# A change to a kernel

A Trainium2 kernel in Tile. Each change is traced through the code before it is run; then its result is given, and at the end why.

## The inputs

From the reference program:

~~~python
D_MODEL = 1024
BATCH = 1
SEQ = 512
DEPTH = 2
GRID_W = 64
CTX_LEN = 256
EPS = 1e-6
D_CONV = 256
CONV_GROUPS = 4
CONV_W = 3
D_SGU = 256
SGU_HEADS = 4
SGU_HEAD_DIM = D_SGU // SGU_HEADS
SGU_CHUNK = 128
N_HEADS = 8
N_KV_HEADS = 2
HEAD_DIM = 64
Q_PER_KV = N_HEADS // N_KV_HEADS
D_ATTN = N_HEADS * HEAD_DIM
WINDOW = 128
BLOCK = 128
ROPE_THETA = 10000.0
ROPE_AXIS_DIM = HEAD_DIM // 2
ROPE_FREQS = ROPE_AXIS_DIM // 2
D_MIX = D_CONV + D_SGU + D_ATTN
CONV_END = 3 * D_CONV
SGU_END = CONV_END + 2 * D_SGU
Q_END = SGU_END + D_ATTN
K_END = Q_END + N_KV_HEADS * HEAD_DIM
D_IN = K_END + N_KV_HEADS * HEAD_DIM
N_KEYS = 128
N_EXPERTS = N_KEYS * N_KEYS
PEER_HEADS = 8
PEER_TOPK = 16
PEER_DQ = 256
PEER_DHALF = PEER_DQ // 2
EXPERT_CHUNK = 128
kernel_name = "hybrid_parallel_heads_peer_dit"
_drawn_inputs = setup_inputs
def setup_inputs(seed: int = 0) -> dict:
    key = jax.random.key(seed)
    ks = jax.random.split(key, 24)
    n = jax.random.normal
    f32 = jnp.float32
    return {
        "x": n(ks[0], (BATCH, SEQ, D_MODEL), f32),
        "c": n(ks[1], (BATCH, D_MODEL), f32),
        "ctx": n(ks[2], (BATCH, CTX_LEN, D_MODEL), f32),
        "c_ctx": n(ks[3], (D_MODEL,), f32),
        "w_ada": n(ks[4], (DEPTH, D_MODEL, 6 * D_MODEL), f32) * (0.5 * D_MODEL ** -0.5),
        "b_ada": n(ks[5], (DEPTH, 6 * D_MODEL), f32) * 0.02,
        "norm1_g": 1.0 + 0.05 * n(ks[6], (DEPTH, D_MODEL), f32),
        "norm2_g": 1.0 + 0.05 * n(ks[7], (DEPTH, D_MODEL), f32),
        "w_in": n(ks[8], (DEPTH, D_MODEL, D_IN), f32) * D_MODEL ** -0.5,
        "conv_w": n(ks[9], (DEPTH, CONV_W, D_CONV), f32) * CONV_W ** -0.5,
        "sgu_norm_g": 1.0 + 0.05 * n(ks[10], (DEPTH, D_SGU), f32),
        "sgu_w": n(ks[11], (DEPTH, SGU_HEADS, SGU_CHUNK, SGU_CHUNK), f32) * SGU_CHUNK ** -0.5,
        "sgu_b": 1.0 + 0.1 * n(ks[12], (DEPTH, SGU_HEADS, SGU_CHUNK), f32),
        "attn_sink": 0.5 * n(ks[13], (DEPTH, N_HEADS), f32),
        "mix_norm_g": 1.0 + 0.05 * n(ks[14], (DEPTH, D_MIX), f32),
        "w_out": n(ks[15], (DEPTH, D_MIX, D_MODEL), f32) * D_MIX ** -0.5,
        "peer_wq": n(ks[16], (DEPTH, D_MODEL, PEER_HEADS * PEER_DQ), f32) * D_MODEL ** -0.5,
        "peer_keys": n(ks[17], (DEPTH, PEER_HEADS, 2, N_KEYS, PEER_DHALF), f32) * PEER_DHALF ** -0.5,
        "peer_u": n(ks[18], (DEPTH, N_EXPERTS, D_MODEL), f32) * D_MODEL ** -0.5,
        "peer_v": n(ks[19], (DEPTH, N_EXPERTS, D_MODEL), f32) * 0.5,
        "final_g": 1.0 + 0.05 * n(ks[20], (D_MODEL,), f32),
    }
def setup_inputs(seed=0):
    import zlib
    import numpy as np
    out = dict(_drawn_inputs(seed))
    spreads = {}
    factors = {'sgu_norm_g': 4.586, 'sgu_b': 3.064, 'attn_sink': 8.0}
    for name, (base, spread) in spreads.items():
        noise = np.random.default_rng([zlib.crc32(name.encode()), seed]).standard_normal(out[name].shape)
        drawn = base * np.exp(spread * noise) if base else spread * noise
        out[name] = __import__('jax').numpy.asarray(drawn.astype(out[name].dtype))
    for name, factor in factors.items():
        out[name] = (out[name] * factor).astype(out[name].dtype)
    return out
~~~

## The kernel

This version passes the check below. Parts that the changes do not touch are left out, as marked.

~~~python
import math
from contextlib import ExitStack
import numpy as np
import concourse.bass as bass
import concourse.tile as tile
from concourse import mybir
from concourse._compat import with_exitstack
F32 = mybir.dt.float32
F32R = mybir.dt.float32r
BF = mybir.dt.bfloat16
F16 = mybir.dt.float16
I32 = mybir.dt.int32
U32 = mybir.dt.uint32
AF = mybir.ActivationFunctionType
ALU = mybir.AluOpType
AX = mybir.AxisListType
PSUM = bass.MemoryType.PSUM
DRAM = bass.MemoryType.DRAM
P = 128
D = 1024
K = D // P
L = 512
C = 256
NL = L // P
NCT = C // P
DEPTH = 2
EPS = 1e-6
HEADS = 8
TOPK = 16
NKEYS = 128
NEG = -1e30
RSQ_MAGIC = float(0x5F3759DF)
CAND = [TOPK // (a + 1) for a in range(TOPK)]
OFFS = [sum(CAND[:a]) for a in range(TOPK)]
NCAND = sum(CAND)
GS = 8
GPAD = 1024
RAWB = 7
NGATH = [2, 1]
GT = 16
AHEAD = [74, 50]
AHP = [26, 26]
AHT = [40, 24]
TKP = [32, 0]
TKT = [64, 0]
TKE = [0, 0]
WSC = 4096.0
SGUP = 4
PPB = [3, 3]
FR = [1, 2]
SPB = 2
PWU = [0.5, 0]
PEND = [4, 4]
ADF = [0, 2]
EARLY = [1, 1, 1]
PC_N1, PC_N2, PC_MIX, PC_SGU, PC_CONV, PC_BADA = 0, 8, 16, 24, 26, 32
PC_COLS = 80
SH1, S1, G1, SH2, S2, G2 = range(6)
@with_exitstack
def kernel_body(ctx: ExitStack, tc: tile.TileContext, a):
    nc = tc.nc
    out = a["out"]
    cpool = ctx.enter_context(tc.tile_pool(name="cpool", bufs=1))
    cur = {}
    tiny = ctx.enter_context(tc.tile_pool(name="tiny", bufs=2))
    hpool = ctx.enter_context(tc.tile_pool(name="hpool", bufs=1))
    psum = ctx.enter_context(tc.tile_pool(name="psum", bufs=2, space=PSUM))
    dram = ctx.enter_context(tc.tile_pool(name="dram", bufs=1, space=DRAM))
    uid = [0]
    def nm(s):
        uid[0] += 1
        return f"{s}_{uid[0]}"
    def T(pool, shape, dt, tag, bufs=None):
        kw = {} if bufs is None else {"bufs": bufs}
        return pool.tile(shape, dt, name=nm(tag), tag=tag, **kw)
    def ps_mm(shape=(P, 512)):
        return T(psum, list(shape), F32, "mm")
    def ps_sc(shape=(P, 1024)):
        return T(psum, list(shape), F32, "sc")
    def ps_tp(shape=(P, 512)):
        return T(psum, list(shape), F32, "tp")
    def const(name, shape, dt=F32, eng=None):
        t = cpool.tile(shape, dt, name="c_" + name)
        (eng or nc.gpsimd).dma_start(t, a[name])
        return t
    x_l = cpool.tile([P, K, L], F32, name="x_l")
    x_c = cpool.tile([P, K, C], F32, name="x_c")
    cc = const("cc", [P, K, 2], eng=nc.sync)
    comb = const("comb", [4, 2], eng=nc.sync)
    nc.gpsimd.dma_start(x_c, a["ctx"])
    for k in range(0, K, 4):
        nc.gpsimd.dma_start(x_l[:, k:k + 4], a["x"][:, k:k + 4])
    ident = const("ident", [P, P])
    pcol = cpool.tile([P, DEPTH, PC_COLS], F32, name="pcol")
# ... lines 95 to 100 left out
    mask_b = cpool.tile([P, 2, P], BF, name="mask_b")
    with tc.tile_pool(name="mload", bufs=1) as mload:
        mask_f = mload.tile([P, 2, P], F32, name="mask_f")
        nc.gpsimd.dma_start(mask_f, a["mask"])
        nc.vector.tensor_copy(mask_b, mask_f)
    ident_b = cpool.tile([P, P], BF, name="ident_b")
    nc.vector.tensor_copy(ident_b, ident)
    ident_r = cpool.tile([P, P], F32R, name="ident_r")
    nc.vector.tensor_copy(ident_r, ident)
    ones = cpool.tile([P, 2], F32, name="ones")
    nc.vector.memset(ones, 1.0)
    sil4 = cpool.tile([P, K, 4], F32, name="sil4")
    nc.vector.memset(sil4, 0.0)
    sil = sil4[:, :, 0:2]
    nc.scalar.activation(sil, cc, AF.Silu)
    cs = cpool.tile([P, K, 4], F32R, name="cs")
    nc.vector.tensor_copy(cs[:, :, 0:2], sil)
    nc.vector.tensor_tensor(cs[:, :, 2:4], sil, cs[:, :, 0:2].bitcast(F32), op=ALU.subtract)
    mods = cpool.tile([P, DEPTH, 48, 2], F32, name="mods")
    modA = cpool.tile([P, DEPTH, 2, K, 2], F32, name="modA")
    def mcol(l, part, k, s):
        return mods[:, l, part * K + k, s:s + 1]
    def load_split(src, shape=(P, K, P)):
        raw = T(cur["raw"], list(shape), F32, "raw")
        nc.sync.dma_start(raw, src)
        hi = T(cur["raw"], list(shape), F32R, "whi", bufs=cur["wb"])
        lo = T(cur["raw"], list(shape), F32R, "wlo", bufs=cur["wb"])
        nc.scalar.activation(hi, raw, AF.Copy)
        nc.vector.tensor_tensor(lo, raw, hi.bitcast(F32), op=ALU.subtract)
        return hi, lo
    def ada_q(st, l, part, hf, q):
        if q == 0:
            st["ps"] = ps_sc([4, 1024])[:, 0:512]
        ps = st["ps"]
        src = a["w_ada"][l, 2 * part + hf, q]
        if l == 0 and part in (SH1, S1) and q % 2 == 0:
            raw = T(cur["raw"], [P, 2, 512], F32, "raw")
            nc.sync.dma_start(raw, src)
            ops = [(sil4, raw)]
        else:
            ops = [(cs, w) for w in load_split(src, (P, 2, 512))]
        for j, (c_, w) in enumerate(ops):
            for kk in range(2):
                nc.tensor.matmul(ps, c_[:, 2 * q + kk], w[:, kk], start=(q == 0 and kk == 0 and j == 0),
                                 stop=(q == 3 and kk == 1 and j == len(ops) - 1))
        if q == 3:
            ada_fin(ps, l, part, hf)
    def ada_fin(ps, l, part, hf):
        row = T(tiny, [4, 512], F32, "ada_r")
        nc.scalar.activation(row, ps, AF.Copy)
        pc = ps_tp([P, 4, 2])
        for q in range(4):
            nc.tensor.matmul(pc[:, q], row[:, q * P:(q + 1) * P], comb, start=True, stop=True)
        k0 = part * K + 4 * hf
        nc.vector.tensor_tensor(mods[:, l, k0:k0 + 4, :], pc,
                                pcol[:, l, PC_BADA + k0:PC_BADA + k0 + 4].unsqueeze(2).to_broadcast([P, 4, 2]),
                                op=ALU.add)
        if part in (S1, S2):
            j = 0 if part == S1 else 1
            g = pcol[:, l, (PC_N1, PC_N2)[j] + 4 * hf:(PC_N1, PC_N2)[j] + 4 * hf + 4]
            nc.vector.scalar_tensor_tensor(modA[:, l, j, 4 * hf:4 * hf + 4, :], mods[:, l, k0:k0 + 4, :], 1.0,
                                           g.unsqueeze(2).to_broadcast([P, 4, 2]), op0=ALU.add, op1=ALU.mult)
    def ada(l, parts):
        steps = []
        for p in parts:
            for hf in range(2):
                st = {}
                steps += [(lambda st=st, p=p, hf=hf, q=q: ada_q(st, l, p, hf, q)) for q in range(4)]
        return steps
    def ada_rows(l, j, hf):
        ns = 2 - l
        raw = T(cur["raw"], [P, 2, 512], F32, "raw")
        nc.sync.dma_start(raw, a["w_adt"][l, hf, j])
        if j == 0:
            cur["cb"] = T(cur["cbp"], [P, ns, 512], F32, "cb", bufs=1)
            nc.sync.dma_start(cur["cb"], a["cb"][:, hf, :ns])
            nc.scalar.activation(cur["cb"], cur["cb"], AF.Silu)
        for b in range(2):
            for s in range(ns):
                t = T(cur["np"], [P, 512], F32, "xr", bufs=cur["nb"])
                nc.vector.scalar_tensor_tensor(t, raw[:, b], 1.0, cur["cb"][:, s], op0=ALU.mult, op1=ALU.mult,
                                               accum_out=cur["acc"][:, hf, 2 * j + b, s:s + 1])
        if hf == 1 and j % 4 == 3:
            part = 2 + j // 4
            k0, j0 = part * K, (part - 2) * K
            m = mods[:, l, k0:k0 + K, :ns]
            nc.vector.tensor_tensor(m, cur["acc"][:, 0, j0:j0 + K, :ns], cur["acc"][:, 1, j0:j0 + K, :ns], op=ALU.add)
            nc.vector.tensor_tensor(m, m, pcol[:, l, PC_BADA + k0:PC_BADA + k0 + K].unsqueeze(2).to_broadcast([P, K, ns]),
                                    op=ALU.add)
# ... lines 190 to 193 left out
    def rsqrt(dst, src, inv_n, n):
# ... lines 195 to 198 left out
        nc.vector.tensor_scalar(v, src, inv_n, EPS, op0=ALU.mult, op1=ALU.add)
        nc.vector.tensor_scalar(i1, v.bitcast(I32), 1, None, op0=ALU.logical_shift_right)
        nc.vector.tensor_scalar(i2, i1, -1.0, RSQ_MAGIC, op0=ALU.mult, op1=ALU.add)
        y = i2.bitcast(F32)
        for it in range(3):
            o = dst if it == 2 else T(tiny, [P, n], F32, "rq_y")
            nc.vector.scalar_tensor_tensor(t, y, -0.5, y, op0=ALU.mult, op1=ALU.mult)
            nc.vector.tensor_tensor(t, t, v, op=ALU.mult)
            nc.vector.scalar_tensor_tensor(o, t, 1.5, y, op0=ALU.add, op1=ALU.mult)
            y = o
    def bcast_rows(dst, rstd_col, nt):
        for it in range(nt):
            nc.tensor.matmul(dst[:, it * P:(it + 1) * P], rstd_col(it).to_broadcast([P, P]), ident,
                             start=True, stop=True)
    def stat(st, acc, k, sl, tmp):
        xk = st["x"][:, k, sl]
        if k == 0:
            nc.scalar.activation(acc, xk, AF.Square)
        else:
            sq = tmp()
            nc.scalar.activation(sq, xk, AF.Square)
            nc.vector.tensor_tensor(acc, acc, sq, op=ALU.add)
    def stat_end(st, acc, t0, nt):
        ps = ps_tp([P, nt, 2])
        for it in range(nt):
            nc.tensor.matmul(ps[:, it], acc[:, it * P:(it + 1) * P], ones, start=True, stop=True)
        if st.get("rstd") is None:
            st["rstd"] = T(tiny, [P, st["nt"]], F32, "rstd_" + st["n"])
        rsqrt(st["rstd"][:, t0:t0 + nt], ps[:, :, 0], 1.0 / D, nt)
    def rows(st):
        rb = ps_mm([P, st["T"]])
        rstd, st["rstd"] = st["rstd"], None
        bcast_rows(rb, lambda it: rstd[:, it:it + 1], st["nt"])
        return rb
    def xr_tile(T_):
        return T(cur["np"], [P, 512], F32, "xr", bufs=cur["nb"])[:, :T_]
    def norm_split(st, l, j, pre=None):
        n, T_, s = st["n"], st["T"], st["m"]
        rb = rows(st) if pre is None else None
        hi = T(st["hp"], [P, K, T_], F32R, "hi_" + n)
        lo = T(st["hp"], [P, K, T_], F32R, "lo_" + n)
        for k in range(K):
            A = modA[:, l, j, k, s:s + 1]
            B = mcol(l, SH1 if j == 0 else SH2, k, s)
            if pre is None:
                xr = xr_tile(T_)
                nc.vector.scalar_tensor_tensor(xr, st["x"][:, k], A, rb, op0=ALU.mult, op1=ALU.mult)
            else:
                xr = pre[:, k]
            nc.scalar.activation(hi[:, k], xr, AF.Identity, bias=B)
            nc.vector.scalar_tensor_tensor(lo[:, k], xr, B, hi[:, k].bitcast(F32), op0=ALU.add, op1=ALU.subtract)
        return hi, lo
    def norm_pre(st, dst):
        acc = dst[:, 0]
        for k in range(K):
            stat(st, acc, k, slice(0, st["T"]), lambda: xr_tile(st["T"]))
        stat_end(st, acc, 0, st["nt"])
    def norm_xr(st, l, dst):
        rb = rows(st)
        for k in range(K):
            nc.vector.scalar_tensor_tensor(dst[:, k], st["x"][:, k], modA[:, l, 0, k, st["m"]:st["m"] + 1], rb,
                                           op0=ALU.mult, op1=ALU.mult)
    def proj(w, h):
        (whi, wlo), (hhi, hlo) = w, h
        T_ = hhi.shape[2]
        ps = ps_mm([P, T_])
        for k in range(K):
            nc.tensor.matmul(ps, whi[:, k], hhi[:, k], start=(k == 0), stop=False)
            nc.tensor.matmul(ps, whi[:, k], hlo[:, k], start=False, stop=False)
            nc.tensor.matmul(ps, wlo[:, k], hhi[:, k], start=False, stop=(k == K - 1))
        return ps
    def proj_tok(src, h):
        hhi, hlo = h
        nt = hhi.shape[2] // P
        ps = ps_sc([P, nt, 256])
        for it in range(nt):
# ... lines 275 to 285 left out
    def layer(l):
        last = l == DEPTH - 1
        los = ExitStack()
        G = {}
        H2 = []
        gp = los.enter_context(tc.tile_pool(name=nm("gpool"), bufs=1))
        G["p"] = gp
        G["E"] = gp.tile([P, NGATH[l], P], I32, name=nm("E"))
        G["WC"] = gp.tile([P, NGATH[l], P], F32, name=nm("WC"))
        for it in range(NGATH[l]):
            G["ht", it] = T(gp, [P, D], F32, f"ht{it}")
            G["dots", it] = gp.tile([P, P], F32, name=nm("dots"))
            G["wg", it] = gp.tile([P, P], F32, name=nm("wg"))
            G["dst", it] = (x_c, 1, it) if not last else (x_l, 0, NL - NGATH[l] + it)
        def to_tok(h, g0, t0, n):
            hi, lo = h
            for it in range(n):
                sl = slice((t0 + it) * P, (t0 + it + 1) * P)
                for hf in range(2):
                    ps = ps_tp()
                    for k in range(4):
                        k_ = 4 * hf + k
                        nc.tensor.matmul(ps[:, k * P:(k + 1) * P], hi[:, k_, sl], ident_r, start=True, stop=False)
                        nc.tensor.matmul(ps[:, k * P:(k + 1) * P], lo[:, k_, sl], ident_r, start=False, stop=True)
                    nc.scalar.activation(G["ht", g0 + it][:, hf * 512:(hf + 1) * 512], ps, AF.Copy)
        def picks(II, JJ, W, sl):
            nc.vector.scalar_tensor_tensor(G["E"], II[:, sl].rearrange("p t h k -> p t (h k)"), float(NKEYS),
                                           JJ[:, sl].rearrange("p t h k -> p t (h k)"), op0=ALU.mult, op1=ALU.add)
            nc.vector.tensor_copy(G["WC"], W[:, sl].rearrange("p t h k -> p t (h k)"))
        G["to_tok"], G["picks"] = to_tok, picks
        with ExitStack() as es:
            rawp = es.enter_context(tc.tile_pool(name=nm("raw"), bufs=4 + l))
            cur.update(raw=rawp, wb=2 + l)
            mp = es.enter_context(tc.tile_pool(name=nm("mix"), bufs=1))
            wk = es.enter_context(tc.tile_pool(name=nm("mixw"), bufs=2))
            cmix = ExitStack()
            cp = cmix.enter_context(tc.tile_pool(name=nm("cmix"), bufs=1))
# ... lines 323 to 326 left out
            if last:
                q0 = mp.tile([P, 3, L], F32R, name=nm("q0"))
            q, kk, vt, y, vz, ks, qsp, qs_ = {}, {}, {}, {}, {}, {}, {}, {}
            for st in both:
                n, T_, nt = st["n"], st["T"], st["nt"]
                ks[n] = [mp.tile([P, T_], F32R, name=nm("ks")) for _ in range(2)]
                vt[n] = mp.tile([P, nt, P], F32, name=nm("vt"))
            for st in full:
                n, T_, nt = st["n"], st["T"], st["nt"]
                pool = mp if n == "l" else cp
                q[n] = pool.tile([P, 4, T_], F32, name=nm("q"))
                y[n] = pool.tile([P, K, T_], F32, name=nm("y"))
                vz[n] = pool.tile([P, nt, 256], F32, name=nm("vz"))
            H = {}
# ... lines 341 to 354 left out
            cos = mp.tile([P, L], F32, name=nm("cos"))
            nc.sync.dma_start(cos, a["cos"])
            sin = mp.tile([P, L], F32, name=nm("sin"))
            nc.sync.dma_start(sin, a["sin"])
            sguw = mp.tile([P, 4, P], F32, name=nm("sguw"))
            nc.sync.dma_start(sguw, a["sgu_w"][l])
            sgub = mp.tile([P, 2, P], F32, name=nm("sgub"))
            nc.sync.dma_start(sgub, a["sgu_b"][l])
            def rope(dst, ps):
                xs = T(wk, [P, 640], F32, "pt")[:, :L]
                nc.scalar.activation(xs, ps, AF.Copy)
                pr = ps_tp([P, L])
                nc.tensor.matmul(pr, rot, xs, start=True, stop=True)
                t1 = T(wk, [P, 640], F32, "pp", bufs=PPB[l])[:, :L]
                nc.vector.tensor_tensor(t1, pr, sin, op=ALU.mult)
                nc.vector.tensor_tensor(dst, xs, cos, op=ALU.mult)
                nc.vector.tensor_tensor(dst, dst, t1, op=ALU.add)
# ... lines 372 to 407 left out
            def do_conv(st, b, ps):
                n, T_ = st["n"], st["T"]
                z = T(wk, [P, 640], F32, "pp", bufs=PPB[l])[:, :T_ + 2]
                nc.vector.memset(z[:, 0:1], 0.0)
                nc.vector.memset(z[:, T_ + 1:T_ + 2], 0.0)
                nc.vector.tensor_tensor(z[:, 1:T_ + 1], y[n][:, 2 + b], ps, op=ALU.mult)
                w = [pcol[:, l, PC_CONV + 2 * j + b:PC_CONV + 2 * j + b + 1] for j in range(3)]
                t = T(wk, [P, 640], F32, "pp", bufs=PPB[l])[:, :T_]
                nc.vector.tensor_scalar(t, z[:, 0:T_], w[0], None, op0=ALU.mult)
                nc.vector.scalar_tensor_tensor(t, z[:, 1:T_ + 1], w[1], t, op0=ALU.mult, op1=ALU.add)
                nc.vector.scalar_tensor_tensor(t, z[:, 2:T_ + 2], w[2], t, op0=ALU.mult, op1=ALU.add)
                nc.vector.tensor_tensor(y[n][:, b], t, y[n][:, b], op=ALU.mult)
# ... lines 420 to 447 left out
            def split_k(n):
                for s in range(2):
                    r, o = slice(s * 64, (s + 1) * 64), slice((1 - s) * 64, (2 - s) * 64)
                    t = ks[n][s]
                    nc.scalar.activation(t[r], kk[n][r], AF.Copy)
                    nc.vector.tensor_tensor(t[o], kk[n][r], t[r].bitcast(F32), op=ALU.subtract)
            def split_q(st_, m):
                n, T_ = st_["n"], st_["T"]
                if last and m == 0:
                    A, B = q0[:, 0:2], q0[:, 2]
                else:
                    if n not in qs_:
                        qs_[n] = [T(st_["hp"], [P, K, T_], F32R, s + n) for s in ("hi_", "lo_")]
                    A, B = qs_[n][0][:, 2 * m:2 * m + 2], qs_[n][1][:, m]
                A = [A[:, 0], A[:, 1]]
# ... lines 463 to 540 left out
            def group_norm(st, ks, acc):
                n, T_, nt = st["n"], st["T"], st["nt"]
                ps = ps_tp([P, nt, 2])
                for it in range(nt):
                    nc.tensor.matmul(ps[:, it], acc[:, it * P:(it + 1) * P], ones, start=True, stop=True)
                rstd = T(tiny, [P, nt], F32, "rstdg_" + n)
                rsqrt(rstd, ps[:, :, 0], 1.0 / (P * len(ks)), nt)
                rb = ps_mm([P, T_])
                bcast_rows(rb, lambda it: rstd[:, it:it + 1], nt)
                for k in ks:
                    xr = y[n][:, k]
                    nc.vector.tensor_tensor(xr, xr, rb, op=ALU.mult)
            def merge_split(st, ks_):
                n, T_ = st["n"], st["T"]
                if ks_[0] == 0:
                    st["Y"] = [T(st["hp"], [P, K, T_], F32R, s + n) for s in ("hi_", "lo_")]
                hi, lo = st["Y"]
                for k in ks_:
                    xr = y[n][:, k]
                    gc = pcol[:, l, PC_MIX + k:PC_MIX + k + 1]
                    nc.scalar.activation(hi[:, k], xr, AF.Copy, scale=gc)
                    nc.vector.scalar_tensor_tensor(lo[:, k], xr, gc, hi[:, k].bitcast(F32), op0=ALU.mult,
                                                   op1=ALU.subtract)
            def merge_start(st):
                n, T_, y_ = st["n"], st["T"], y[st["n"]]
                sq = vz[n].rearrange("p n c -> p (n c)")
                for ks in ([0, 1], [2, 3]):
                    for j, k in enumerate(ks):
                        nc.scalar.activation(sq[:, j * T_:(j + 1) * T_], y_[:, k], AF.Square)
                    nc.vector.tensor_tensor(sq[:, :T_], sq[:, :T_], sq[:, T_:2 * T_], op=ALU.add)
                    group_norm(st, ks, sq[:, :T_])
            def merge_stat(st, m):
                n = st["n"]
                nc.scalar.activation(q[n][:, m], y[n][:, 4 + m], AF.Square)
                if m:
                    nc.vector.tensor_tensor(q[n][:, 0], q[n][:, 0], q[n][:, m], op=ALU.add)
                if m == 3:
                    merge_split(st, [0, 1, 2, 3])
                    group_norm(st, [4, 5, 6, 7], q[n][:, 0])
                    merge_split(st, [4, 5, 6, 7])
            def w_out(st, b):
                ps = proj(load_split(a["w_out"][l, b]), st["Y"])
                xk = st["x"][:, b]
                nc.vector.scalar_tensor_tensor(xk, ps, mcol(l, G1, b, st["m"]), xk, op0=ALU.mult, op1=ALU.add)
                acc = y[st["n"]][:, 0]
                stat(st, acc, b, slice(0, st["T"]), lambda: xr_tile(st["T"]))
                if b == K - 1:
                    stat_end(st, acc, 0, st["nt"])
            cur["cbp"] = mp if last else cp
            cur["acc"] = cur["cbp"].tile([P, 2, 32, 2], F32, name=nm("ada_a"))
            fillers = [(lambda j=j, hf=hf: ada_rows(l, j, hf)) for hf in range(2) for j in range(16)]
            if not last:
                more = ada(1, [SH1, S1])
                fillers = [f for i in range(16) for f in fillers[2 * i:2 * i + 2] + more[i:i + 1]]
            def fill(n):
                for _ in range(min(n, len(fillers))):
                    fillers.pop(0)()
            if last:
                fill(ADF[0])
            for i, blk in enumerate((15, 14, 10, 11, 12, 13, 0, 2, 4, 1, 3, 5, 8, 6, 7)):
                sts = both if blk >= 14 else full
                if blk == 8:
                    w = [load_split(a["w_sv"][l, q], (P, 4, 256)) for q in range(2)]
                else:
                    w = first if blk == 15 else load_split(a["w_in"][l, blk])
                for st in sts:
                    put(st, blk, w)
                    fill((ADF[1] if last else FR[st is st_l]) if blk != 8 else 0)
            fill(99)
            fillers += [(lambda m=m, n_=n_: do_attn(st_l, n_, m)) for m in range(4) for n_ in range(NL)]
            fillers.insert(SGUP if last else 0, lambda: do_sgu(st_l))
            fillers += [(lambda b=b: w_out(st_l, b)) for b in range(K)]
            fillers += [lambda: H2.append(norm_split(st_l, l, 1))]
            if not last:
                do_sgu(st_c)
# ... lines 616 to 624 left out
                with ExitStack() as ct:
                    tp_ = ct.enter_context(tc.tile_pool(name=nm("ctopk"), bufs=1))
# ... lines 627 to 630 left out
                    W, II, JJ = [tp_.tile([P, NCT, HEADS, TOPK], F32, name=nm("wij")) for _ in range(3)]
                    topk(l, st_c, hc, W, II, JJ, tp_, 1, lambda hp: fill(1), EARLY[0])
                    picks(II, JJ, W, slice(0, NCT))
            fill(99)
# ... lines 635 to 638 left out
    def topk(l, st, h_, W, II, JJ, pool, nb, hook, early):
        n, T_, nt = st["n"], st["T"], st["nt"]
        SV = pool.tile([P, nt, HEADS, 2, TOPK], F32, name=nm("SV"))
        SIF = pool.tile([P, nt, HEADS, 2, TOPK], F32, name=nm("SIF"))
        FV = pool.tile([P, nt, HEADS, TOPK], F32, name=nm("FV"))
        N1 = TOPK - 1
        def top16(src, w, vals, idx):
            rep = T(pool, [P, P], F32, "rep", bufs=2)[:, :w]
            nc.vector.max(vals[:, 0:8], src)
            nc.vector.match_replace(rep, vals[:, 0:8], src, NEG)
            nc.vector.max(vals[:, 8:16], rep)
            nc.vector.max_index(idx[:, 0:8], vals[:, 0:8], src)
            nc.vector.max_index(idx[:, 8:16], vals[:, 8:16], rep)
        def t3(tag, dt=F32):
            return T(pool, [P, nt, TOPK], dt, tag, bufs=2)
        def head_top(h):
            cand = T(pool, [P, nt, NCAND], F32, "cand", bufs=2)
            for a0, a1 in ((0, 1), (1, 2), (2, 3), (3, 4), (4, 5), (5, 8), (8, 16)):
                c = CAND[a0]
# ... lines 658 to 666 left out
            nc.vector.tensor_copy(fif, fi)
            dif = T(pool, [P, 2, nt, N1], F32, "dif", bufs=2)
            for p in range(2):
                nc.vector.tensor_tensor(dif[:, p], SIF[:, :, h, p, 1:], SIF[:, :, h, p, :N1], op=ALU.subtract)
            nc.vector.scalar_tensor_tensor(dif[:, 0], dif[:, 0], 64.0, offc[:, 1:2, 1:].to_broadcast([P, nt, N1]),
                                           op0=ALU.mult, op1=ALU.add)
            ge = T(pool, [P, nt, TOPK, N1], F32, "ge", bufs=1)
            sh = [P, nt, TOPK, N1]
            def stair(x, thr, d, res):
                nc.vector.tensor_tensor(ge, x.unsqueeze(3).to_broadcast(sh),
                                        thr.unsqueeze(1).unsqueeze(1).to_broadcast(sh), op=ALU.is_ge)
                nc.vector.tensor_tensor(ge, ge, d.unsqueeze(2).to_broadcast(sh), op=ALU.mult)
                nc.vector.tensor_reduce(res, ge, axis=AX.X, op=ALU.add)
# ... lines 680 to 683 left out
            oi = t3("oi", I32)
            nc.vector.tensor_scalar(oi, xi, 63, None, op0=ALU.bitwise_and)
            of = t3("of")
            nc.vector.tensor_copy(of, oi)
            nc.vector.tensor_tensor(xs, xs, of, op=ALU.subtract)
            nc.vector.scalar_tensor_tensor(II[:, :, h], xs, 1.0 / 64,
                                           SIF[:, :, h, 0, 0:1].to_broadcast([P, nt, TOPK]), op0=ALU.mult, op1=ALU.add)
            nc.vector.tensor_tensor(of, fif, of, op=ALU.subtract)
            stair(of, iota[:, 1:TOPK], dif[:, 1], xs)
            nc.vector.tensor_tensor(JJ[:, :, h], xs, SIF[:, :, h, 1, 0:1].to_broadcast([P, nt, TOPK]), op=ALU.add)
        for hp in range(2 * HEADS):
            h, p = divmod(hp, 2)
            key = T(pool, [P, P], F32, "key", bufs=1 + nb)
            nc.sync.dma_start(key, a["keys"][l, hp])
            ps = proj(load_split(a["wq"][l, hp]), h_)
            qT = T(pool, [P, T_], F32, "qT", bufs=1 + nb)
            nc.scalar.activation(qT, ps, AF.Copy)
            pt = ps_tp([P, nt, P])
            for it in range(nt):
                nc.tensor.matmul(pt[:, it], qT[:, it * P:(it + 1) * P], key, start=True, stop=True)
            ss = T(pool, [P, nt, P], F32, "ss", bufs=1 + nb)
            nc.scalar.activation(ss, pt, AF.Copy)
            if early:
                hook(hp)
            si = T(pool, [P, nt, TOPK], U32, "si", bufs=2)
            for it in range(nt):
                top16(ss[:, it], P, SV[:, it, h, p], si[:, it])
            nc.vector.tensor_copy(SIF[:, :, h, p], si)
            if p == 1:
                head_top(h)
            if not early:
                hook(hp)
        nc.vector.tensor_tensor(W, FV, FV[:, :, :, 0:1].to_broadcast([P, nt, HEADS, TOPK]), op=ALU.subtract)
        nc.scalar.activation(W, W, AF.Exp)
        sm = T(tiny, [P, nt, HEADS], F32, "g_sm")
# ... lines 719 to 721 left out
    gd = dram.tile([P, L * NKEYS + GPAD], F32, name="gd")
    gv = gd[:, :L * NKEYS].rearrange("p (b i t) -> p b i t", i=NKEYS, t=GT)
    ad = dram.tile([max(AHEAD), P, L], F32, name="ad")
    def peer(l, last, G, h_):
        e0 = l * NKEYS * NKEYS
        with ExitStack() as es:
            cur["raw"] = es.enter_context(tc.tile_pool(name=nm("raw"), bufs=RAWB))
            cur["wb"] = 3
            ng_ = NGATH[l]
            TD = L - ng_ * P if last else L
            td = TD // P
            order = {}
            for i in range(NKEYS):
                if (i + 1) * AHEAD[l] // NKEYS > i * AHEAD[l] // NKEYS:
                    order[i] = len(order)
            spilled = sorted(order)
            def u_phase(i):
                ps = proj(load_split(a["u_t"][l, i]), (h_[0][:, :, :TD], h_[1][:, :, :TD]))
                t = T(cur["st"], [P, L], F32, "a")[:, :TD]
                nc.scalar.activation(t, ps, AF.Gelu_apprx_tanh)
                if i in order:
                    nc.sync.dma_start(ad[order[i], :, :TD], t)
                    return None
                return t
            jobs = []
            def gather(tab, it, k):
                g = T(cur["raw"], [P, D], F32, "raw")
                nc.gpsimd.indirect_dma_start(out=g, out_offset=None, in_=tab, in_offset=bass.IndirectOffsetOnAxis(
                    ap=G["E"][:, it, k:k + 1], axis=0), element_offset=e0 * D)
                return g
            def u_job(it, k):
                g = gather(a["u_n"], it, k)
                nc.vector.scalar_tensor_tensor(g, g, 1.0, G["ht", it], op0=ALU.mult, op1=ALU.mult,
                                               accum_out=G["dots", it][:, k:k + 1])
                if k == P - 1:
                    nc.scalar.activation(G["wg", it], G["dots", it], AF.Gelu_apprx_tanh)
                    nc.vector.tensor_tensor(G["wg", it], G["wg", it], G["WC"][:, it], op=ALU.mult)
            def v_job(it, k):
                g = gather(a["v_n"], it, k)
                if k == 0:
                    G["acc", it] = T(G["p"], [P, D], F32, f"ht{it}")
                    nc.vector.tensor_scalar(G["acc", it], g, G["wg", it][:, k:k + 1], None, op0=ALU.mult)
                else:
                    nc.vector.scalar_tensor_tensor(G["acc", it], g, G["wg", it][:, k:k + 1], G["acc", it], op0=ALU.mult,
                                                   op1=ALU.add)
                if k == P - 1:
                    xd, ms, ct = G["dst", it]
                    for hf in range(2):
                        ps = ps_tp()
                        for q in range(4):
                            kk = 4 * hf + q
                            nc.tensor.transpose(ps[:, q * P:(q + 1) * P], G["acc", it][:, kk * P:(kk + 1) * P], ident)
                        for q in range(4):
                            kk = 4 * hf + q
                            xk = xd[:, kk, ct * P:(ct + 1) * P]
                            nc.vector.scalar_tensor_tensor(xk, ps[:, q * P:(q + 1) * P], mcol(l, G2, kk, ms), xk,
                                                           op0=ALU.mult, op1=ALU.add)
                    st = st_l if last else st_c
                    acc = T(cur["st"], [P, L], F32, "a")[:, :P]
                    for kk in range(K):
                        stat(st, acc, kk, slice(ct * P, (ct + 1) * P),
                             lambda: T(cur["st"], [P, L], F32, "a")[:, :P])
                    stat_end(st, acc, ct, 1)
            for it in range(ng_):
                jobs += [(u_job, it, k) for k in range(P)]
            for it in range(ng_):
                jobs += [(v_job, it, k) for k in range(P)]
            done = [0]
            def tick(n):
                for f, it, k in jobs[done[0]:done[0] + max(n, 0)]:
                    f(it, k)
                    done[0] += 1
            nxt = [0]
            def upto(nu, nt):
                while nxt[0] < min(nu, AHEAD[l]):
                    u_phase(spilled[nxt[0]])
                    nxt[0] += 1
                tick(nt - done[0])
            gtp = es.enter_context(tc.tile_pool(name=nm("gtp"), bufs=1))
            def gt_tile():
                return T(gtp, [P, L // GT, GS, GT], F32, "gt", bufs=1)
            gt = gt_tile()
            with ExitStack() as es1:
                mid = es1.enter_context(tc.tile_pool(name=nm("mid"), bufs=1))
                cur["st"] = es1.enter_context(tc.tile_pool(name=nm("spill"), bufs=SPB))
                W, II, JJ = [mid.tile([P, NL, HEADS, TOPK], F32, name=nm("wij")) for _ in range(3)]
                def hook(hp):
                    upto(AHP[l] * (hp + 1) // (2 * HEADS), TKP[l] * (hp + 1) // (2 * HEADS))
                with ExitStack() as es2:
                    tp_ = es2.enter_context(tc.tile_pool(name=nm("topk"), bufs=1))
# ... lines 812 to 816 left out
                with ExitStack() as es2:
                    tw = es2.enter_context(tc.tile_pool(name=nm("gw"), bufs=2))
                    iota16 = T(tw, [P, P, GT], F16, "iota16", bufs=1)
                    nc.vector.tensor_copy(iota16, iota.unsqueeze(2).to_broadcast([P, P, GT]))
                    for it in range(td):
                        pt = ps_tp([P, 3, P])
                        for j, src in enumerate((II, JJ, W)):
                            nc.tensor.transpose(pt[:, j], src[:, it].rearrange("p h k -> p (h k)"), ident)
                        ij = T(tw, [P, 2, P], F16, "ij")
                        nc.scalar.activation(ij, pt[:, 0:2], AF.Copy)
                        wt = T(tw, [P, P], F32, "wt")
                        nc.scalar.activation(wt, pt[:, 2], AF.Copy, scale=WSC)
                        wh = T(tw, [P, 2, P], F16, "wh")
                        nc.scalar.activation(wh[:, 0], wt, AF.Copy)
                        nc.vector.tensor_tensor(wh[:, 1], wt, wh[:, 0], op=ALU.subtract)
                        for tb in range(P // GT):
                            sl = slice(tb * GT, (tb + 1) * GT)
                            sh = [P, P, GT]
                            def bc(x):
                                return x.unsqueeze(1).to_broadcast(sh)
                            oj = T(tw, sh, F16, "oj")
                            oi = T(tw, sh, F16, "oi", bufs=1)
# ... lines 839 to 841 left out
                            for q in range(2):
                                o = T(tw, sh, F16, f"wo{q}")
                                nc.vector.tensor_tensor(o, oi, bc(wh[:, q, sl]), op=ALU.mult)
                                wo.append(o)
                            gs = T(tw, [P, NKEYS, GT], F32, "gs")
                            for t4 in range(0, GT, 4):
                                ps = ps_sc([P, 2, 512])[:, 0].rearrange("p (t i) -> p t i", t=4)
                                for u in range(4):
                                    t = t4 + u
                                    for q in range(2):
                                        nc.tensor.matmul(ps[:, u], oj[:, :, t], wo[q][:, :, t], start=(q == 0),
                                                         stop=(q == 1))
                                nc.scalar.activation(gs[:, :, t4:t4 + 4].rearrange("p i t -> p t i"), ps, AF.Copy,
                                                     scale=1.0 / WSC)
                            nc.sync.dma_start(gv[:, it * (P // GT) + tb], gs)
                            nc.scalar.activation(gt[:, it * (P // GT) + tb], gs[:, 0:GS], AF.Copy)
                            ntb = td * (P // GT)
                            j = it * (P // GT) + tb + 1
                            upto(AHP[l] + AHT[l] * j // ntb, TKP[l] + TKT[l] * min(j, ntb - TKE[l]) // (ntb - TKE[l]))
                    upto(NKEYS, 0)
            with ExitStack() as es2:
                vp = es2.enter_context(tc.tile_pool(name=nm("vp"), bufs=2))
                cur["st"] = es2.enter_context(tc.tile_pool(name=nm("stash"), bufs=4))
                ng = NKEYS // GS
                nstep = (NKEYS - AHEAD[l]) * PWU[l] + NKEYS - PEND[l]
                rest = len(jobs) - done[0]
                step = [0]
                def pace(w):
                    step[0] += w
                    tick(max(0, min(rest, int(rest * step[0] / nstep)) - (rest - (len(jobs) - done[0]))))
                for g in range(ng):
                    ws = [None] * GS
                    if g:
                        gt = gt_tile()
                        nc.sync.dma_start(gt[:, :TD // GT], gv[:, :TD // GT, g * GS:(g + 1) * GS, :])
                    for c in range(GS):
                        i = g * GS + c
                        if i in order:
                            A = T(cur["st"], [P, L], F32, "a")[:, :TD]
                            nc.sync.dma_start(A, ad[order[i], :, :TD])
                        else:
                            A = u_phase(i)
                        v3 = A.rearrange("p (b t) -> p b t", t=GT)
                        nc.vector.tensor_tensor(v3, v3, gt[:, :TD // GT, c, :], op=ALU.mult)
                        hi = T(vp, [P, L], F32R, "ahi", bufs=GS + 2)[:, :TD]
                        lo = T(vp, [P, L], F32R, "alo", bufs=GS + 2)[:, :TD]
                        nc.scalar.activation(hi, A, AF.Copy)
                        nc.vector.tensor_tensor(lo, A, hi.bitcast(F32), op=ALU.subtract)
                        ws[c] = (hi, lo)
                        if i not in order:
                            pace(PWU[l])
                    for db in range(K):
                        vh, vl = load_split(a["v_b"][l, g, db], (P, GS, P))
                        ps = ps_sc([P, 2, 512])[:, 0, :TD]
                        for c in range(GS):
                            wh, wl = ws[c]
                            nc.tensor.matmul(ps, vh[:, c], wh, start=(c == 0), stop=False)
                            nc.tensor.matmul(ps, vh[:, c], wl, start=False, stop=False)
                            nc.tensor.matmul(ps, vl[:, c], wh, start=False, stop=(c == GS - 1))
                        nc.vector.scalar_tensor_tensor(x_l[:, db, :TD], ps, mcol(l, G2, db, 0), x_l[:, db, :TD], op0=ALU.mult,
                                                       op1=ALU.add)
                        if g == ng - 1:
                            if db == 0:
                                acc = gt_tile().rearrange("p b c t -> p (b c t)")[:, :TD]
                            stat(st_l, acc, db, slice(0, TD), lambda: T(cur["st"], [P, L], F32, "a")[:, :TD])
                            if db == K - 1:
                                stat_end(st_l, acc, 0, td)
                        pace(1)
    for l in range(DEPTH):
        layer(l)
    o = T(hpool, [P, K, L], F32, "hi_l")
    rb = rows(st_l)
    for k in range(K):
        nc.vector.scalar_tensor_tensor(o[:, k], x_l[:, k], fg[:, k:k + 1], rb, op0=ALU.mult, op1=ALU.mult)
        nc.sync.dma_start(out[:, k], o[:, k])
def _heads_perm():
    idx = []
    for m in range(4):
        for h in (m, m + 4):
            idx += list(range(h * 64, (h + 1) * 64))
    return np.array(idx)
def _consts():
    f = np.float32
    rows = L // 64
    row = np.repeat(np.arange(rows), 64).astype(f)
    col = np.tile(np.arange(64), rows).astype(f)
    inv = np.power(f(10000.0), -np.arange(16, dtype=f) / f(16)).astype(f)
    ar = row[:, None] * inv[None, :]
    ac = col[:, None] * inv[None, :]
    ang = np.concatenate([ar, ar, ac, ac], axis=-1).astype(f)
    cos = np.tile(np.cos(ang).astype(f).T, (2, 1))
    sin = np.tile(np.sin(ang).astype(f).T, (2, 1))
# ... lines 934 to 939 left out
    mask = np.zeros((P, 2, P), f)
    mask[:, 0][i[None, :] < i[:, None]] = NEG
    mask[:, 1][i[None, :] > i[:, None]] = NEG
    offc = np.zeros((P, 2, TOPK), f)
    offc[:, 0] = np.array(OFFS, f)
    offc[:, 1, 1:] = np.diff(np.array(OFFS, f))
    return {
        "ident": np.eye(P, dtype=f), "rot": rot, "cos": cos, "sin": sin, "mask": mask,
        "iota": np.broadcast_to(i.astype(f), (P, P)), "offc": offc,
        "comb": np.concatenate([np.eye(2, dtype=f), np.eye(2, dtype=f)], axis=0),
    }
def _blocks(w, nb):
    d = w.shape[0]
    return w.reshape(d, K, P, nb, P).transpose(0, 3, 2, 1, 4)
def _cols(v):
    return v.reshape(v.shape[0], -1, P).transpose(2, 0, 1)
def _layout(inp):
    n = {k: np.asarray(v) for k, v in inp.items()}
# ... lines 958 to 972 left out
    r["u_t"] = n["peer_u"].reshape(DEPTH, NKEYS, P, K, P).transpose(0, 1, 4, 3, 2)
    r["u_n"] = n["peer_u"].reshape(DEPTH * NKEYS * NKEYS, D)
    r["v_b"] = n["peer_v"].reshape(DEPTH, NKEYS // GS, GS, P, K, P).transpose(0, 1, 4, 3, 2, 5)
    r["v_n"] = n["peer_v"].reshape(DEPTH * NKEYS * NKEYS, D)
    mg = np.concatenate([n["mix_norm_g"][:, :512], n["mix_norm_g"][:, 512:][:, hp]], axis=1)
    conv = n["conv_w"].reshape(DEPTH, 3, 2, P).transpose(3, 0, 1, 2).reshape(P, DEPTH, 6)
# ... lines 979 to 982 left out
    b = n["sgu_b"].reshape(DEPTH, 2, 2, 1, P)
    r["sgu_b"] = np.broadcast_to(b, (DEPTH, 2, 2, 64, P)).transpose(0, 2, 3, 1, 4).reshape(DEPTH, P, 2, P)
    r["sink"] = np.broadcast_to(n["attn_sink"][None], (P, DEPTH, HEADS))
    r.update(_consts())
    return {k: np.ascontiguousarray(v) for k, v in r.items()}
def kernel(**inputs):
    import concourse.bacc as _bacc
    import concourse.tile as _tile
    from concourse.bass_utils import run_bass_kernel_spmd as _run
    nc = _bacc.Bacc("TRN2", target_bir_lowering=False, num_devices=1)
    arrays, args = {}, {}
    for name, arr in _layout(inputs).items():
        arrays[f"in_{name}_dram"] = arr
        args[name] = nc.dram_tensor(f"in_{name}_dram", arr.shape, mybir.dt.from_np(arr.dtype), kind="ExternalInput").ap()
    args["out"] = nc.dram_tensor("out_0_dram", (P, K, L), F32, kind="ExternalOutput").ap()
    with _tile.TileContext(nc) as tc:
        kernel_body(tc, args)
    r = _run(nc, [arrays], core_ids=[0])
    o = np.asarray(r.results[0]["out_0_dram"])
    return np.ascontiguousarray(o.transpose(2, 1, 0).reshape(1, L, D))
~~~

## The check

Each version is built for the chip and then run in the instruction-level simulator with its race detector on. The run must end, and the outputs must be finite and agree with the reference within bounds. A version can fail by a data race, a semaphore race, a deadlock, NaN or inf, wrong values, a read of memory that it has not written, or a refusal by the build. The simulator fills memory that was never written with NaN and refuses most reads of bytes that still belong to an earlier tile. Tile gives a tile its slot at its first write; tiles of one tag take their slots in the order in which the code first writes them, while other ready work may be reordered; a deadlock over slots is found when the kernel is built.

## Change 1, to the kernel above

~~~diff
--- before.py
+++ after.py
@@ -36,23 +36,28 @@
 GS = 8
 GPAD = 1024
 RAWB = 7
+RXB = 2
+STB = 5
+LAG = [0, 0]
 NGATH = [2, 1]
 GT = 16
-AHEAD = [74, 50]
-AHP = [26, 26]
-AHT = [40, 24]
-TKP = [32, 0]
-TKT = [64, 0]
+AHEAD = [74, 62]
+AHP = [16, 20]
+AHT = [54, 36]
+TKP = [16, 0]
+TKT = [104, 0]
 TKE = [0, 0]
 WSC = 4096.0
 SGUP = 4
 PPB = [3, 3]
 FR = [1, 2]
 SPB = 2
-PWU = [0.5, 0]
+PWU = [2, 2]
 PEND = [4, 4]
 ADF = [0, 2]
 EARLY = [1, 1, 1]
+ABUF = [10, 10]
+EXC = [{6: (0, 1)}, {6: (0, 1)}]
 PC_N1, PC_N2, PC_MIX, PC_SGU, PC_CONV, PC_BADA = 0, 8, 16, 24, 26, 32
 PC_COLS = 80
 SH1, S1, G1, SH2, S2, G2 = range(6)
@@ -120,8 +125,13 @@
     modA = cpool.tile([P, DEPTH, 2, K, 2], F32, name="modA")
     def mcol(l, part, k, s):
         return mods[:, l, part * K + k, s:s + 1]
+    def raw_tile(shape):
+        ring[0] += 1
+        pool = cur["rx"] if cur.get("rx") and ring[0] % (RAWB + RXB) >= RAWB else cur["raw"]
+        return T(pool, list(shape), F32, "raw")
+    ring = [0]
     def load_split(src, shape=(P, K, P)):
-        raw = T(cur["raw"], list(shape), F32, "raw")
+        raw = raw_tile(shape)
         nc.sync.dma_start(raw, src)
         hi = T(cur["raw"], list(shape), F32R, "whi", bufs=cur["wb"])
         lo = T(cur["raw"], list(shape), F32R, "wlo", bufs=cur["wb"])
@@ -745,19 +755,17 @@
                 return t
             jobs = []
             def gather(tab, it, k):
-                g = T(cur["raw"], [P, D], F32, "raw")
+                g = raw_tile([P, D])
                 nc.gpsimd.indirect_dma_start(out=g, out_offset=None, in_=tab, in_offset=bass.IndirectOffsetOnAxis(
                     ap=G["E"][:, it, k:k + 1], axis=0), element_offset=e0 * D)
                 return g
-            def u_job(it, k):
-                g = gather(a["u_n"], it, k)
+            def u_job(it, k, g):
                 nc.vector.scalar_tensor_tensor(g, g, 1.0, G["ht", it], op0=ALU.mult, op1=ALU.mult,
                                                accum_out=G["dots", it][:, k:k + 1])
                 if k == P - 1:
                     nc.scalar.activation(G["wg", it], G["dots", it], AF.Gelu_apprx_tanh)
                     nc.vector.tensor_tensor(G["wg", it], G["wg", it], G["WC"][:, it], op=ALU.mult)
-            def v_job(it, k):
-                g = gather(a["v_n"], it, k)
+            def v_job(it, k, g):
                 if k == 0:
                     G["acc", it] = T(G["p"], [P, D], F32, f"ht{it}")
                     nc.vector.tensor_scalar(G["acc", it], g, G["wg", it][:, k:k + 1], None, op0=ALU.mult)
@@ -787,10 +795,14 @@
             for it in range(ng_):
                 jobs += [(v_job, it, k) for k in range(P)]
             done = [0]
+            late = []
             def tick(n):
                 for f, it, k in jobs[done[0]:done[0] + max(n, 0)]:
-                    f(it, k)
+                    late.append((f, it, k, gather(a["u_n"] if f is u_job else a["v_n"], it, k)))
                     done[0] += 1
+                    while len(late) > (LAG[l] if done[0] < len(jobs) else 0):
+                        j = late.pop(0)
+                        j[0](*j[1:])
             nxt = [0]
             def upto(nu, nt):
                 while nxt[0] < min(nu, AHEAD[l]):
@@ -861,7 +873,11 @@
                     upto(NKEYS, 0)
             with ExitStack() as es2:
                 vp = es2.enter_context(tc.tile_pool(name=nm("vp"), bufs=2))
-                cur["st"] = es2.enter_context(tc.tile_pool(name=nm("stash"), bufs=4))
+                cur["st"] = es2.enter_context(tc.tile_pool(name=nm("stash"), bufs=STB))
+                if RXB:
+                    cur["rx"] = es2.enter_context(tc.tile_pool(name=nm("rx"), bufs=RXB))
+                    es2.callback(lambda: cur.pop("rx"))
+                    ring[0] = -1
                 ng = NKEYS // GS
                 nstep = (NKEYS - AHEAD[l]) * PWU[l] + NKEYS - PEND[l]
                 rest = len(jobs) - done[0]
@@ -869,27 +885,32 @@
                 def pace(w):
                     step[0] += w
                     tick(max(0, min(rest, int(rest * step[0] / nstep)) - (rest - (len(jobs) - done[0]))))
-                for g in range(ng):
-                    ws = [None] * GS
-                    if g:
+                ready = {}
+                def prep(g, c):
+                    nonlocal gt
+                    if g and c == 0:
                         gt = gt_tile()
                         nc.sync.dma_start(gt[:, :TD // GT], gv[:, :TD // GT, g * GS:(g + 1) * GS, :])
+                    i = g * GS + c
+                    if i in order:
+                        A = T(cur["st"], [P, L], F32, "a")[:, :TD]
+                        nc.sync.dma_start(A, ad[order[i], :, :TD])
+                    else:
+                        A = u_phase(i)
+                    v3 = A.rearrange("p (b t) -> p b t", t=GT)
+                    nc.vector.tensor_tensor(v3, v3, gt[:, :TD // GT, c, :], op=ALU.mult)
+                    hi = T(vp, [P, L], F32R, "ahi", bufs=ABUF[l])[:, :TD]
+                    lo = T(vp, [P, L], F32R, "alo", bufs=ABUF[l])[:, :TD]
+                    nc.scalar.activation(hi, A, AF.Copy)
+                    nc.vector.tensor_tensor(lo, A, hi.bitcast(F32), op=ALU.subtract)
+                    ready[g, c] = (hi, lo)
+                    if i not in order:
+                        pace(PWU[l])
+                for g in range(ng):
                     for c in range(GS):
-                        i = g * GS + c
-                        if i in order:
-                            A = T(cur["st"], [P, L], F32, "a")[:, :TD]
-                            nc.sync.dma_start(A, ad[order[i], :, :TD])
-                        else:
-                            A = u_phase(i)
-                        v3 = A.rearrange("p (b t) -> p b t", t=GT)
-                        nc.vector.tensor_tensor(v3, v3, gt[:, :TD // GT, c, :], op=ALU.mult)
-                        hi = T(vp, [P, L], F32R, "ahi", bufs=GS + 2)[:, :TD]
-                        lo = T(vp, [P, L], F32R, "alo", bufs=GS + 2)[:, :TD]
-                        nc.scalar.activation(hi, A, AF.Copy)
-                        nc.vector.tensor_tensor(lo, A, hi.bitcast(F32), op=ALU.subtract)
-                        ws[c] = (hi, lo)
-                        if i not in order:
-                            pace(PWU[l])
+                        if (g, c) not in ready:
+                            prep(g, c)
+                    ws = [ready.pop((g, c)) for c in range(GS)]
                     for db in range(K):
                         vh, vl = load_split(a["v_b"][l, g, db], (P, GS, P))
                         ps = ps_sc([P, 2, 512])[:, 0, :TD]
@@ -907,6 +928,9 @@
                             if db == K - 1:
                                 stat_end(st_l, acc, 0, td)
                         pace(1)
+                        if g < ng - 1:
+                            for c in EXC[l].get(db, ()):
+                                prep(g + 1, c)
     for l in range(DEPTH):
         layer(l)
     o = T(hpool, [P, K, L], F32, "hi_l")
@@ -995,7 +1019,7 @@
         arrays[f"in_{name}_dram"] = arr
         args[name] = nc.dram_tensor(f"in_{name}_dram", arr.shape, mybir.dt.from_np(arr.dtype), kind="ExternalInput").ap()
     args["out"] = nc.dram_tensor("out_0_dram", (P, K, L), F32, kind="ExternalOutput").ap()
-    with _tile.TileContext(nc) as tc:
+    with _tile.TileContext(nc, schedule_with_timeline_sim=True) as tc:
         kernel_body(tc, args)
     r = _run(nc, [arrays], core_ids=[0])
     o = np.asarray(r.results[0]["out_0_dram"])
~~~

### Trace

1. Hunks in order.
 - Constants: new `RXB=2`, `STB=5`, `LAG=[0,0]`, `ABUF=[10,10]`, `EXC`; altered `AHEAD`, `AHP`, `AHT`, `TKP`, `TKT`, `PWU`.
 - `raw_tile` and `ring`: tag "raw" is taken from `cur["raw"]` or `cur["rx"]`; `load_split` uses it.
 - `gather` uses `raw_tile`; `u_job` and `v_job` receive `g` as an argument.
 - `tick`: gathers first, puts the job in `late`, then pops.
 - Stash pool 4 → 5; new pool "rx" with 2 slots, removed from `cur` by a callback; `ring[0] = -1`.
 - The body of the c loop becomes `prep(g, c)`, with results in `ready`; after db 6, `prep(g + 1, 0)` and `prep(g + 1, 1)` run early.
 - `TileContext(nc, schedule_with_timeline_sim=True)`.

2. Names. `ring = [0]` comes after `def raw_tile` but before any call, and `ring[0] += 1` is an item assignment, so no nonlocal is needed. `peer` does `ring[0] = -1` on the same list. `nonlocal gt` in `prep` binds to `gt = gt_tile()` in `peer`, an enclosing function. `u_job` and `v_job` are closures of `peer`, visible to `tick`. All names resolve.

3. Does the new scheduling of constants leave `ad` or `order` inconsistent? `order` gains one entry whenever `(i+1)*AHEAD//128` rises, so exactly 74 and 62 entries. `ad` has `max(AHEAD)` = 74 rows, so every index fits. Layer 0 reaches 16+54 = 70 u phases in the mid stage, layer 1 20+36 = 56; `upto(NKEYS, 0)` completes 74 and 62, because it is bounded by `min(nu, AHEAD[l])`. Its `tick(0 - done)` is negative and clipped by `max(n, 0)`. Every row of `ad` that is read later has been written by then.

4. Jobs. Layer 0 has 256 u jobs and 256 v jobs. The mid stage reaches 16+104 = 120, all u jobs, so no v job sees the spill pool. `rest` = 392. `nstep` = (128-74)*2 + 124 = 232, while the full weight is 54*2 + 128 = 236. The weight 232 is reached after db 3 of the last group, where 392*232/232 gives 392, so all jobs run. Layer 1: `rest` = 256, `nstep` = 66*2+124 = 256, full weight 260; again finished at db 3. No job is dropped.

5. `tick`. With `LAG` 0 the loop `while len(late) > 0` pops immediately after each append, so each trip is gather then job, as before. Table choice: `a["u_n"] if f is u_job else a["v_n"]` matches the old per-function gathers. At most one gathered tile waits, so the ring of raw slots is not held by `late`. `late` is empty after every tick.

6. Raw ring. After `ring[0] = -1`, counts 0..6 go to `cur["raw"]`, 7 and 8 to `cur["rx"]`, 9 to raw again. Every raw user is 4096 bytes a partition: (8,128), (2,512), (4,256) and [P, 1024] in fp32. Could a raw tile be lost to a closed pool? The callback is registered after the pool is entered, so ExitStack runs `cur.pop("rx")` first and the pool closes next. Outside this block `cur.get("rx")` is None and raw goes to `cur["raw"]`. `whi` and `wlo` stay in `cur["raw"]` with `wb` = 3.

7. Space in the last stage. Above the parts common to both stages (raw, gtp, gpool, hpool, constants), the new total is ahi 10*2 KiB + alo 10*2 KiB + stash 5*2 KiB + rx 2*4 KiB = 59,392 bytes. The earlier stage that already fits has mid 3*2048 = 6144, spill 2*2048 = 4096, and gw: iota16 4096, ij 1024, wt 1024, wh 1024, oj 8192, oi 4096, wo0 and wo1 16384, gs 16384, which is 52,224. Together 62,464 bytes. Those pools are closed before vp opens, so the later peak is lower than one already allocated, and that stage itself is not enlarged by the diff.

8. `ahi`/`alo` slots. `ABUF` is 10, equal to the old `GS + 2`. Group 0 preps eight tiles: slots 1..8. After db 6 `prep(1,0)` and `prep(1,1)` take 9 and 10, while the eight tiles of group 0 still await the db 7 matmuls. Would an eleventh be asked for before db 7? `EXC` has only key 6 with (0, 1), so the next request is `prep(1,2)`, after db 7 in the code; it reuses the slot of (0,0), released by the c = 0 matmuls of db 7. Middle trip, g = 7: two tiles already prepared, `(g, c) not in ready` skips c = 0 and 1, six more make eight, then two early ones make ten. Last, g = 15: `g < ng - 1` is false, no early prep. Exactly full, never over.

9. The single `gt` slot. `prep(g+1, 0)` calls `gt_tile()` and DMAs into it at db 6 of group g. All readers of the old gt are the eight multiplications in the preps of group g, issued before that db loop. The DMA waits for their release, and nothing in db 7 reads gt. `prep(g+1, 1..7)` read the rebound `gt`. In group 15 `acc = gt_tile()` at db 0 follows all eight preps, and no later prep wants gt. For group 0, c = 0 keeps the gt filled by the mid stage because `if g and c == 0` is false.
 Slice g*8..g*8+7 of `gv` is the right one for `gt[..., c, :]` with c the same local index, and `i = g * GS + c`.

10. Stash "a". In `prep`, A is written by DMA or `u_phase`, multiplied, then read by the ACT copy and the subtraction, and only then `pace` runs. So a final `v_job` inside it holds acc plus a rotating square, 2 of 5 slots. The stat tiles at the last group come and go before `pace(1)`. No tile waits on a later one.

11. PSUM. An early prep at db 6 may run `u_phase`, which takes "mm", while v accumulations use "sc". The db 6 group has its `stop` and evacuation already in the code, and db 7 starts on another "sc" tile. The banks are "sc" 2*2, "mm" 2, "tp" 2, eight in all. The PSUM rule in the Trainium skill that two accumulation groups open at once in a bank × quadrant cannot both use `first_mm` is not touched: live tiles have separate banks.

12. Statistics. In layer 1 the last `v_job` at db 3 runs `stat_end(st_l, acc, 3, 1)` and the main path at db 7 runs `stat_end(st_l, acc, 0, 3)`. The first creates `st["rstd"]`, the second fills columns 0..2 of the same tile. `rows` reads it after both. x_l columns 384..511 (v job) and 0..383 (main) are disjoint.

13. The `schedule_with_timeline_sim` argument changes the order chosen; its acceptance by the builder is not visible here. Since each slot's release precedes the next use of its tag in the code, the oldest unfinished instruction can always proceed under code-order first writes. Engine operands are unchanged: gathers still cast nothing and run from gpsimd, as the Trainium skill requires for indirect DMA.

14. Weighing. No fault found. The riskiest access is the early gt reload together with the ten ahi/alo tiles; it is closed by `EXC` being only `{6: (0, 1)}` with `ABUF` 10, and by all gt readers of group g preceding its db loop. The residual doubt is the scheduler argument. The version is expected to pass.

Verdict before the run: it passes the check (chance of passing: 88 in 100).

### Result

The version passed the check.

## Why change 1 passed

A near version read memory that it had not written, or went out of bounds:

~~~text
RuntimeError: Attempt to read data for sbuf tensor gt_2523_12607 (id: 1995) accessed memory that's potentially conflicting with
  - gt_1327_5783 (line 75, id: 1055)
~~~

From that version to this one (the hunks that bear on the fault; 9 others are left out):

~~~diff
--- before.py
+++ after.py
@@ -870,25 +886,30 @@
                     step[0] += w
                     tick(max(0, min(rest, int(rest * step[0] / nstep)) - (rest - (len(jobs) - done[0]))))
+                ready = {}
+                def prep(g, c):
+                    nonlocal gt
+                    if g and c == 0:
+                        gt = gt_tile()
+                        nc.sync.dma_start(gt[:, :TD // GT], gv[:, :TD // GT, g * GS:(g + 1) * GS, :])
+                    i = g * GS + c
+                    if i in order:
+                        A = T(cur["st"], [P, L], F32, "a")[:, :TD]
+                        nc.sync.dma_start(A, ad[order[i], :, :TD])
+                    else:
+                        A = u_phase(i)
+                    v3 = A.rearrange("p (b t) -> p b t", t=GT)
+                    nc.vector.tensor_tensor(v3, v3, gt[:, :TD // GT, c, :], op=ALU.mult)
+                    hi = T(vp, [P, L], F32R, "ahi", bufs=ABUF[l])[:, :TD]
+                    lo = T(vp, [P, L], F32R, "alo", bufs=ABUF[l])[:, :TD]
+                    nc.scalar.activation(hi, A, AF.Copy)
+                    nc.vector.tensor_tensor(lo, A, hi.bitcast(F32), op=ALU.subtract)
+                    ready[g, c] = (hi, lo)
+                    if i not in order:
+                        pace(PWU[l])
                 for g in range(ng):
-                    ws = [None] * GS
-                    if g:
-                        gt = gt_tile()
-                        nc.sync.dma_start(gt[:, :2], gv[:, :2, g * GS:(g + 1) * GS, :])
                     for c in range(GS):
-                        i = g * GS + c
-                        if i in order:
-                            A = T(cur["st"], [P, L], F32, "a")[:, :TD]
-                            nc.sync.dma_start(A, ad[order[i], :, :TD])
-                        else:
-                            A = u_phase(i)
-                        v3 = A.rearrange("p (b t) -> p b t", t=GT)
-                        nc.vector.tensor_tensor(v3, v3, gt[:, :TD // GT, c, :], op=ALU.mult)
-                        hi = T(vp, [P, L], F32R, "ahi", bufs=GS + 2)[:, :TD]
-                        lo = T(vp, [P, L], F32R, "alo", bufs=GS + 2)[:, :TD]
-                        nc.scalar.activation(hi, A, AF.Copy)
-                        nc.vector.tensor_tensor(lo, A, hi.bitcast(F32), op=ALU.subtract)
-                        ws[c] = (hi, lo)
-                        if i not in order:
-                            pace(PWU[l])
+                        if (g, c) not in ready:
+                            prep(g, c)
+                    ws = [ready.pop((g, c)) for c in range(GS)]
                     for db in range(K):
                         vh, vl = load_split(a["v_b"][l, g, db], (P, GS, P))
~~~

The easiest place to break is the single-slot reload of `gt`. `gt_tile()` has `bufs=1`, so each new group's tile reuses the bytes of the group before. In `prep`, `nc.sync.dma_start(gt[:, :TD // GT], gv[:, :TD // GT, g * GS:(g + 1) * GS, :])` fills 32 blocks of 16 tokens in layer 0 (TD = 512) and 24 in layer 1 (TD = 384). The multiply reads exactly `gt[:, :TD // GT, c, :]`, so write and read extents match.

The near version loaded only `gt[:, :2]` and read `:TD // GT`. Blocks 2 onward were never written under the new tile and still belonged to its predecessor in the slot. The message names the pair: a read of `gt_2523_12607` conflicting with `gt_1327_5783`. That this is the first reload, at g = 1 of layer 0 after the tile filled in the mid stage, is likely.

The deciding rule is the checker's stated refusal to read bytes that still belong to an earlier tile. On a chip blocks 2 onward would keep the gates of group 0, since no later reload writes them, and would scale the wrong experts; not run.

The early reload after db 6 is safe because all eight preps of group g stand before its db loop, and ten `ahi`/`alo` slots hold eight live tiles plus the two early ones.

The trace in hindsight. The forecast was right. Step 9 decided it: it follows the one `gt` slot through the early reload and checks that the `gv` slice and the local index c agree. It did not compare the extent loaded with the extent read, 32 blocks in layer 0 and 24 in layer 1, which is what the near version broke. The job totals (392 and 256), the weights (232 and 256), the byte sums (59,392 and 62,464), ten slots and eight banks all recount correctly. One detail of step 3 is off without effect: `tick(0 - done)` is negative only in layer 0, while in layer 1 no job has run by then (`TKP` and `TKT` are 0) and the argument is zero. The result settles the open doubt of step 13: `schedule_with_timeline_sim=True` is accepted and gives a passing order in the simulator.

To carry over. When a reload into a single-slot tile is moved into a helper, compare the extent the DMA writes with the extent its consumers read, for each layer's size, as well as the slot's release order.
